# A change to a kernel

A Trainium2 kernel in Tile. Each change is traced through the code before it is run; then its result is given, and at the end why.

## The inputs

From the reference program:

~~~python
D_MODEL = 1024
BATCH = 1
SEQ = 512
DEPTH = 1
N_MEM = 256
EPS = 1e-6
ML_HEADS = 4
ML_QK_DIM = 128
ML_V_DIM = D_MODEL // ML_HEADS
ML_CHUNK = 64
ML_QK_W = ML_HEADS * ML_QK_DIM
ML_V_W = ML_HEADS * ML_V_DIM
FX_HEADS = 8
FX_HEAD_DIM = D_MODEL // FX_HEADS
FX_BLOCK = 128
FX_W = FX_HEADS * FX_HEAD_DIM
XA_HEADS = 4
XA_HEAD_DIM = D_MODEL // XA_HEADS
N_GROUPS = 4
EXPERTS_PER_GROUP = 8
N_EXPERTS = N_GROUPS * EXPERTS_PER_GROUP
TOP_K = 2
D_EXPERT = D_MODEL // 2
IN_SPLITS = (ML_QK_W, ML_QK_W, ML_V_W, ML_V_W, ML_HEADS, ML_HEADS,
             FX_W, FX_W, FX_W, FX_HEADS, D_MODEL, D_MODEL)
D_IN = 2 * ML_QK_W + 2 * ML_V_W + 2 * ML_HEADS + 3 * FX_W + FX_HEADS + 2 * D_MODEL
kernel_name = 'hybrid_mlstm_fox_hmoe_block'
_drawn_inputs = setup_inputs
def setup_inputs(seed: int = 0) -> dict:
    key = jax.random.key(seed)
    ks = jax.random.split(key, 32)
    f32 = jnp.float32
    L = DEPTH
    def nrm(k, shape, scale):
        return jax.random.normal(k, shape, f32) * scale
    def gain(k, shape):
        return 1.0 + 0.05 * jax.random.normal(k, shape, f32)
    return {
        'x': nrm(ks[0], (BATCH, SEQ, D_MODEL), 1.0),
        'mem': nrm(ks[1], (BATCH, N_MEM, D_MODEL), 1.0),
        'g_mix': gain(ks[2], (L, D_MODEL)),
        'w_in': nrm(ks[3], (L, D_MODEL, D_IN), D_MODEL ** -0.5),
        'b_ml_i': nrm(ks[4], (L, ML_HEADS), 0.1),
        'b_ml_f': jnp.linspace(3.0, 6.0, ML_HEADS, dtype=f32) + nrm(ks[5], (L, ML_HEADS), 0.1),
        'b_fx_f': jnp.linspace(1.0, 5.0, FX_HEADS, dtype=f32) + nrm(ks[6], (L, FX_HEADS), 0.1),
        'b_gate_ml': nrm(ks[7], (L, D_MODEL), 0.02),
        'b_gate_fx': nrm(ks[8], (L, D_MODEL), 0.02),
        'g_ml_head': gain(ks[9], (L, ML_V_W)),
        'w_proj_ml': nrm(ks[10], (L, ML_V_W, D_MODEL), ML_V_W ** -0.5),
        'w_proj_fx': nrm(ks[11], (L, FX_W, D_MODEL), FX_W ** -0.5),
        'w_out': nrm(ks[12], (L, D_MODEL, D_MODEL), D_MODEL ** -0.5),
        'g_xq': gain(ks[13], (L, D_MODEL)),
        'g_xmem': gain(ks[14], (L, D_MODEL)),
        'w_xq': nrm(ks[15], (L, D_MODEL, D_MODEL), D_MODEL ** -0.5),
        'w_xkv': nrm(ks[16], (L, D_MODEL, 2 * D_MODEL), D_MODEL ** -0.5),
        'w_xo': nrm(ks[17], (L, D_MODEL, D_MODEL), D_MODEL ** -0.5),
        'g_moe': gain(ks[18], (L, D_MODEL)),
        'w_rg': nrm(ks[19], (L, D_MODEL, N_GROUPS), D_MODEL ** -0.5),
        'b_rg': nrm(ks[20], (L, N_GROUPS), 0.01),
        'w_re': nrm(ks[21], (L, D_MODEL, N_EXPERTS), D_MODEL ** -0.5),
        'b_re': nrm(ks[22], (L, N_EXPERTS), 0.01),
        'w_gate': nrm(ks[23], (L, N_EXPERTS, D_MODEL, D_EXPERT), D_MODEL ** -0.5),
        'w_up': nrm(ks[24], (L, N_EXPERTS, D_MODEL, D_EXPERT), D_MODEL ** -0.5),
        'w_down': nrm(ks[25], (L, N_EXPERTS, D_EXPERT, D_MODEL), D_EXPERT ** -0.5),
        'g_final': gain(ks[26], (D_MODEL,)),
    }
def setup_inputs(seed=0):
    import zlib
    import numpy as np
    out = dict(_drawn_inputs(seed))
    spreads = {}
    factors = {'b_ml_i': 64.0,
     'b_gate_ml': 5.953,
     'b_gate_fx': 6.421,
     'g_xq': 3.392,
     'g_xmem': 4.158,
     'b_rg': 39.07,
     'b_re': 34.312,
     'g_moe': 3.833}
    for name, (base, spread) in spreads.items():
        noise = np.random.default_rng([zlib.crc32(name.encode()), seed]).standard_normal(out[name].shape)
        drawn = base * np.exp(spread * noise) if base else spread * noise
        out[name] = jnp.asarray(drawn.astype(out[name].dtype))
    for name, factor in factors.items():
        out[name] = (out[name] * factor).astype(out[name].dtype)
    return out
~~~

## The kernel

This version passes the check below. Parts that the changes do not touch are left out, as marked.

~~~python
from contextlib import ExitStack
import numpy as np
import concourse.bass as bass
import concourse.tile as tile
from concourse import bacc, bass_utils, mybir
from concourse.masks import make_identity
F32 = mybir.dt.float32
F32R = mybir.dt.float32r
BF = mybir.dt.bfloat16
F16 = mybir.dt.float16
I32 = mybir.dt.int32
U32 = mybir.dt.uint32
AF = mybir.ActivationFunctionType
OP = mybir.AluOpType
AX = mybir.AxisListType
PSUM = bass.MemoryType.PSUM
P = 128
T = 512
NB = T // P
D = 1024
KB = D // P
EPS = 1e-6
XS = 1024.0
FAR = 1.0e6
BIG = 1.0e30
ML_H, ML_DK, ML_DV = 4, 128, 256
FX_H, FX_D = 8, 128
XA_H, XA_D = 4, 256
N_MEM = 256
NG, EPG, NE = 4, 8, 32
DE = 512
CAP = 64
NPAIR = NE // 2
MAXOV = 16
# ... lines 35 to 41 stand in the diff
C_GML, C_GFX = 6160, 7184
class Ctx:
    pass
def emit(ctx, tc, a):
    nc = tc.nc
    V, S, G, TE, SP = nc.vector, nc.scalar, nc.gpsimd, nc.tensor, nc.sync
    consts = ctx.enter_context(tc.tile_pool(name="consts", bufs=1))
    dram = ctx.enter_context(tc.tile_pool(name="dram", bufs=1, space=bass.MemoryType.DRAM))
    accp = ctx.enter_context(tc.tile_pool(name="accp", bufs=4, space=PSUM))
    attp = ctx.enter_context(tc.tile_pool(name="attp", bufs=2, space=PSUM))
    small = ctx.enter_context(tc.tile_pool(name="small", bufs=8))
    def acc():
        return accp.tile([P, 512], F32, name="acc", tag="acc")
    def pss():
        return attp.tile([P, 512], F32, name="pss", tag="s")
    def pso():
        return attp.tile([P, 512], F32, name="pso", tag="o")
    def left(name, bufs=1):
        return tc.tile_pool(name=name, bufs=bufs, side="left", reuse_waits="tile")
    def right(name, bufs=1):
# ... lines 62 to 68 stand in the diff
    V.memset(mhalf, -0.5)
    zc = consts.tile([P, P], F32, name="zc")
    V.memset(zc, 0.0)
    onec = consts.tile([P, 8], F32, name="onec")
    V.memset(onec, 1.0)
    def rpow(v, n=1, p=P):
        r = small.tile([P, n], F32, name="rpow", tag="rpow")
        G.tensor_tensor(r[:p], v, mhalf[:p, 0:1].to_broadcast([p, n]), op=OP.pow)
        return r
    def mm3(out, ah, al, bh, bl, start, stop, **kw):
        TE.matmul(out, ah, bh, start=start, stop=False, **kw)
        TE.matmul(out, ah, bl, start=False, stop=False, **kw)
        TE.matmul(out, al, bh, start=False, stop=stop, **kw)
    wp = None
    wx = []
    def load_w(src, k0, nk, c0, n):
        i = wx[0] if wx else -1
        if wx:
            wx[0] += 1
        pool, nb = (wx[1], 3) if i == 0 else (wp, 3)
# ... lines 89 to 95 stand in the diff
            h = wp.tile([P, 1024], F32R, name="wh", tag="wh", bufs=2)
            l = wp.tile([P, 1024], F32R, name="wl", tag="wl", bufs=2)
        S.activation(h, raw, AF.Copy)
        V.tensor_sub(l, raw, h.bitcast(F32))
        return h.rearrange("p (j n) -> p j n", j=nk), l.rearrange("p (j n) -> p j n", j=nk)
    def drain(g):
        for _ in g:
            pass
    def proj_cols_g(src, c0, hh, hl, ntok, evac):
        ps = [acc(), acc()]
        for k0 in range(0, KB, 4):
            wh, wl = load_w(src, k0, 4, c0, 256)
            for c in range(2):
                for j in range(4):
                    kb = k0 + j
# ... lines 111 to 115 left out
    def proj_cols(*args):
        drain(proj_cols_g(*args))
    class Rows:
        def __init__(self, src, c0, hh, hl, nb, evac):
            self.a = src, c0, hh, hl, nb, evac
            self.ps = [acc() for _ in range(nb // 2)]
        def load(self, k0):
            return load_w(self.a[0], k0, 4, self.a[1], 256)
        def block(self, k0, w, tb):
            _, _, hh, hl, _, _ = self.a
            o = self.ps[tb // 2][:, (tb % 2) * 256:(tb % 2 + 1) * 256]
            ts = slice(tb * P, (tb + 1) * P)
            for j in range(4):
                kb = k0 + j
                mm3(o, hh[kb][:, ts], hl[kb][:, ts], w[0][:, j], w[1][:, j], kb == 0 and tb % 2 == 0,
                    kb == KB - 1 and tb % 2 == 1, skip_group_check=True)
                yield
        def half(self, k0):
            w = self.load(k0)
            for tb in range(self.a[4]):
                yield from self.block(k0, w, tb)
        def done(self):
            for b in range(self.a[4] // 2):
                self.a[5](2 * b, 2, self.ps[b].rearrange("p (b n) -> p b n", b=2))
        def loads(self):
            self.ws = [self.load(k0) for k0 in (0, 4)]
        def of_block(self, tb):
            for h in range(2):
                yield from self.block(4 * h, self.ws[h], tb)
            self.a[5](tb, 1, self.ps[tb // 2].rearrange("p (b n) -> p b n", b=2)[:, tb % 2:tb % 2 + 1])
    def proj_rows(*args):
        r = Rows(*args)
        drain(r.half(0))
        drain(r.half(4))
        r.done()
    def split(h, l, src, scale=None):
        if scale is None:
            S.activation(h, src, AF.Copy)
# ... lines 154 to 157 left out
    def rstd_of(src, pool, n=D):
        junk = pool.tile([P, n], F32, name="junk", tag="junk")
        ss = small.tile([P, 1], F32, name="ss", tag="ss")
        S.activation(junk, src, AF.Square, accum_out=ss)
# ... lines 162 to 168 left out
    def norm_t(src, gb, pool, hh, hl, tb):
# ... lines 170 to 172 left out
        for j0 in range(0, KB, 4):
            pt = pss()
            for j in range(4):
                TE.transpose(pt[:, j * P:(j + 1) * P], xn[:, (j0 + j) * P:(j0 + j + 1) * P], ident)
            ptv = pt.rearrange("p (j t) -> p j t", j=4)
# ... lines 178 to 180 left out
    wp = ctx.enter_context(left("wp"))
# ... lines 182 to 189 left out
    with left("px") as px:
        xts = []
        for tb in range(NB):
            xts.append(px.tile([P, D], F32, name="xt", tag="xt", bufs=4))
# ... lines 194 to 196 left out
        for tb in range(NB):
# ... lines 198 to 204 left out
    def transpose_rows(dst, rows, n):
        pt = pss()
# ... lines 207 to 212 left out
    def gates():
        with left("pg") as pg:
# ... lines 215 to 228 left out
            cs = pg.tile([12, T], F32, name="cs")
# ... lines 230 to 244 left out
    at = s_at.enter_context(left("at"))
# ... lines 246 to 254 left out
    def qk_evac(store, scale=None):
        def f(c, ps):
            h = at.tile([P, T], F32R, name="qkh", tag="qkh" + store[0], bufs=3)
            l = at.tile([P, T], F32R, name="qkl", tag="qkl" + store[0], bufs=3)
            split(h, l, ps, scale)
            store[1].append((h, l))
# ... lines 261 to 295 left out
    def ml_head(hd, q, k, v, th):
# ... lines 297 to 314 left out
        for tb in range(NB):
# ... lines 316 to 323 left out
            ss = small.tile([P, 1], F32, name="hss", tag="hss")
# ... lines 325 to 334 left out
        for c in range(2):
            pt = pso()
# ... lines 337 to 351 left out
    def fx_head(hd, q, k, v, v0):
        bc = bc_row(4 + hd)
        ph, pl = ptile()
        for tb in range(NB):
# ... lines 356 to 371 left out
            pt = pso()
# ... lines 373 to 377 left out
        for sb in range(NB):
            b0 = 4 * sb if sb < 3 else 11
            b1 = 3 * sb + 4
# ... lines 381 to 407 left out
    def done_ml(nb, th, ps):
        V.scalar_tensor_tensor(A[nb], th, 1.0, ps, op0=OP.add, op1=OP.mult)
# ... lines 410 to 418 left out
    x1p = ctx.enter_context(left("x1p"))
    X1a = x1p.tile([P, NB, D], F32, name="x1")
    X1 = [X1a[:, tb] for tb in range(NB)]
    for tb in range(NB):
        SP.dma_start(X1[tb], a["x"][tb * P:(tb + 1) * P, :])
    s_mg = ExitStack()
    mgp = s_mg.enter_context(left("mg"))
    MG = [(mgp.tile([P, T], F32R, name=f"mgh{i}"), mgp.tile([P, T], F32R, name=f"mgl{i}"))
          for i in range(KB)]
    def done_fx(nb, th, ps):
        V.scalar_tensor_tensor(th, th, 1.0, ps, op0=OP.add, op1=OP.mult)
# ... lines 430 to 434 left out
    r2 = ExitStack()
    kvp = r2.enter_context(right("kv"))
    KT = [(kvp.tile([P, N_MEM], F32R, name=f"kth{i}"), kvp.tile([P, N_MEM], F32R, name=f"ktl{i}"))
          for i in range(KB)]
    VM = (kvp.tile([P, 2, D], F32R, name="vmh"), kvp.tile([P, 2, D], F32R, name="vml"))
    def resid_rows(src, hs, hl_, c):
        def ev(tb, n, ps):
            x = X1a[:, tb:tb + n, c * 256:(c + 1) * 256]
            V.tensor_add(x, x, ps)
        return Rows(src, c * 256, hs, hl_, NB, ev)
    xnp = r2.enter_context(right("xn"))
    XH = xnp.tile([P, KB, T], F32R, name="XH")
    XL = xnp.tile([P, KB, T], F32R, name="XL")
# ... lines 448 to 452 left out
    for b in range(2):
        mt = mp.tile([P, D], F32, name="mt", tag="mt", bufs=1)
        SP.dma_start(mt, a["mem"][b * P:(b + 1) * P, :])
        norm_t(mt, gxm, mp, MH, ML, b)
    mh = [MH[:, k] for k in range(KB)]
    mlo = [ML[:, k] for k in range(KB)]
    for c in range(4):
        rw = resid_rows(a["w_out"], [m[0] for m in MG], [m[1] for m in MG], c)
        if c < 3:
            drain(rw.half(0))
            drain(rw.half(4))
            rw.done()
        else:
            rw.loads()
# ... lines 467 to 473 stand in the diff
          for i in range(KB)]
    with right("xq") as xq:
        gxq = bcast_vec(xq, a["g_xq"], "gxq")
        for tb in range(NB):
            norm_t(X1[tb], gxq, xq, XH, XL, tb)
    for c in range(4):
        def ek(i, ps, c=c):
            split(KT[2 * c + i][0], KT[2 * c + i][1], ps)
        proj_cols(a["w_xkv"], c * 256, mh, mlo, N_MEM, ek)
    for c in range(4):
        def ev(b, n, ps, c=c):
            split(VM[0][:, b:b + n, c * 256:(c + 1) * 256], VM[1][:, b:b + n, c * 256:(c + 1) * 256], ps)
        proj_rows(a["w_xkv"], D + c * 256, mh, mlo, 2, ev)
    sm_.close()
    xh = [XH[:, k] for k in range(KB)]
    xl = [XL[:, k] for k in range(KB)]
    oth, otl = [o[0] for o in OT], [o[1] for o in OT]
    sc = XA_D ** -0.5
    with right("xa") as xa, tc.manual_schedule(engines={mybir.EngineType.PE}):
        PTX = [(xa.tile([P, 2, T], F32R, name=f"pxh{i}"), xa.tile([P, 2, T], F32R, name=f"pxl{i}"))
               for i in range(2)]
        def q_proj(hd, qs):
            def eq(i, ps):
# ... lines 497 to 499 left out
                qs.append((h, l))
            return proj_cols_g(a["w_xq"], hd * 256, xh, xl, T, eq)
        def xa_head(hd, qs, fill):
            ph, pl = PTX[hd % 2]
            pts = [pso(), pso()]
            ws = {}
            def scores(tb):
                ts = slice(tb * P, (tb + 1) * P)
                s = pss()
# ... lines 509 to 511 left out
                mx = small.tile([P, 1], F32, name="mx", tag="mx")
                V.reduce_max(mx, s[:, :N_MEM], axis=AX.X)
                V.tensor_scalar(mx, mx, -sc, None, op0=OP.mult)
                sm = small.tile([P, 1], F32, name="sm", tag="sm")
                w = xa.tile([P, N_MEM], F32, name="xw", tag="xw", bufs=3)
                S.activation(w, s[:, :N_MEM], AF.Exp, bias=mx[:, 0:1], scale=sc, accum_out=sm)
                V.reciprocal(sm, sm)
                V.tensor_scalar(w, w, sm[:, 0:1], None, op0=OP.mult)
                ws[tb] = w
            def turn(tb):
                for m in range(2):
                    TE.transpose(pts[m][:, tb * P:(tb + 1) * P], ws[tb][:, m * P:(m + 1) * P], ident)
            scores(0)
            scores(1)
            fill(3)
            turn(0)
            scores(2)
            fill(3)
            turn(1)
            scores(3)
            fill(3)
            turn(2)
            fill(3)
            turn(3)
            for m in range(2):
                split(ph[:, m], pl[:, m], pts[m])
            fill(99)
            for c in range(2):
                o = pss()
                cs = slice(hd * 256 + c * P, hd * 256 + (c + 1) * P)
                for m in range(2):
                    mm3(o, VM[0][:, m, cs], VM[1][:, m, cs], ph[:, m], pl[:, m], m == 0, m == 1)
                split(OT[2 * hd + c][0], OT[2 * hd + c][1], o)
        qs = []
        drain(q_proj(0, qs))
        rows_o = []
        for hd in range(XA_H):
# ... lines 549 to 551 left out
            else:
                def first_halves():
                    for c in range(2):
                        rows_o.append(resid_rows(a["w_xo"], oth, otl, c))
                        yield from rows_o[c].half(0)
                g, per = first_halves(), 2
            def fill(n, g=g, per=per):
                for _ in range(n * per):
                    if next(g, "end") == "end":
                        return
            xa_head(hd, qs, fill)
            qs = nq
        for rw in rows_o:
            drain(rw.half(4))
            rw.done()
    r2.close()
# ... lines 568 to 605 stand in the diff
    G.iota(c.iot, pattern=[[1, T]], base=0, channel_multiplier=0, allow_small_or_imprecise_dtypes=True)
    c.iot64 = rc.tile([P, P], F32, name="iot64")
    G.iota(c.iot64.rearrange("p (a b) -> p a b", a=2), pattern=[[0, 2], [1, 64]], base=0, channel_multiplier=0,
           allow_small_or_imprecise_dtypes=True)
    c.tokn = rc.tile([P, NB], F32, name="tokn")
    G.iota(c.tokn, pattern=[[P, NB]], base=-2 * T, channel_multiplier=1, allow_small_or_imprecise_dtypes=True)
    c.wparts = rc.tile([P, NB, 2, 3], BF, name="wparts")
    c.onesb = rc.tile([P, P], BF, name="onesb")
    V.memset(c.onesb, 1.0)
    c.before = rc.tile([P, P], BF, name="before")
    G.affine_select(c.before, c.onesb, pattern=[[1, P]], compare_op=OP.is_gt, fill=0.0, base=0,
                    channel_multiplier=-1)
    c.Eb = rc.tile([P, NB, 2, NE], BF, name="eb")
    c.Ab = rc.tile([P, NB, NE], BF, name="ab")
    c.rk = rc.tile([P, NB, 2], F32, name="rk")
    c.R = rc.tile([P, NB, 2, P], F16, name="R")
    c.wf = rc.tile([P, NB, 2], F32, name="wf")
    c.gs = rc.tile([P, NB], F32, name="gs")
    c.dv = rc.tile([P, NB], F32, name="dv")
    c.pts = []
    c.code = rc.tile([P, NB, NE], F32, name="code")
    c.G0 = rc.tile([P, NB, P], F16, name="G0")
    c.GA = rc.tile([P, NB, P], F16, name="GA")
    c.tokf = rc.tile([P, NPAIR], F32, name="tokf")
    c.wsl = rc.tile([P, NPAIR], F32, name="wsl")
    return c
def moe(ctx, tc, a, X2, dram, small, acc, pss, pso, left, right, ident, rpow, wp, c, mraw):
    nc = tc.nc
    V, S, G, TE, SP = nc.vector, nc.scalar, nc.gpsimd, nc.tensor, nc.sync
    rc, iot, Eb, Ab, rk, tokf, wsl = c.pool, c.iot, c.Eb, c.Ab, c.rk, c.tokf, c.wsl
    c.XN = mraw.tile([P, 2, NB, D], F16, name="xn16", tag="xn16", bufs=1)
    def hits(out, tmp, code, tb, n=P):
        V.tensor_scalar(tmp[:, tb, :n], iot[:, :n], code[:, 0:1], None, op0=OP.is_equal)
        return V.scalar_tensor_tensor(out[:, tb, :n], iot[:, :n], code[:, 1:2], tmp[:, tb, :n],
                                        op0=OP.is_equal, op1=OP.add).ins
# ... lines 641 to 677 stand in the diff
        i8 = rc.tile([P, 2, 2, 8], U32, name="i8", tag="i8", bufs=1)
        for i in range(2):
            V.max(m8[:, i, 0], lg[:, i, 0:8])
        for i in range(2):
            V.max_index(i8[:, i, 0], m8[:, i, 0], lg[:, i, 0:8])
        gi = rc.tile([P, 2, 1], F32, name="gi", tag="gi", bufs=1)
        V.tensor_copy(gi, i8[:, :, 0, 0:1])
        oh = rc.tile([P, 2, NG], F32, name="oh", tag="oh", bufs=1)
        V.tensor_tensor(oh, iot[:, None, :NG].to_broadcast([P, 2, NG]), gi.to_broadcast([P, 2, NG]), op=OP.is_equal)
        ex = rc.tile([P, 2, NG, EPG], F32, name="ex", tag="ex", bufs=1)
        V.tensor_mul(ex, lg[:, :, 8:].rearrange("p i (g e) -> p i g e", g=NG),
                     oh[:, :, :, None].to_broadcast([P, 2, NG, EPG]))
        es = rc.tile([P, 2, EPG], F32, name="es", tag="es", bufs=1)
        V.reduce_sum(es, ex.rearrange("p i g e -> p i e g"), axis=AX.X)
# ... lines 692 to 695 left out
        idf = ids[h] = rc.tile([P, 2, 2], F32, name="idf", tag="idf", bufs=2)
        V.tensor_copy(idf, i8[:, :, 1, 0:2])
        V.scalar_tensor_tensor(idf, gi.to_broadcast([P, 2, 2]), float(EPG), idf, op0=OP.mult, op1=OP.add)
        V.tensor_tensor(Eb[:, bs], iot[:, None, None, :NE].to_broadcast([P, 2, 2, NE]),
                        idf[:, :, :, None].to_broadcast([P, 2, 2, NE]), op=OP.is_equal)
        V.tensor_add(Ab[:, bs], Eb[:, bs, 0], Eb[:, bs, 1])
    def place(h):
        bs, idf = slice(2 * h, 2 * h + 2), ids[h]
        pr = pso()
        for i in range(2):
            tb = 2 * h + i
            for t2 in range(tb + 1):
                TE.matmul(pr[:, i * NE:(i + 1) * NE], c.before if t2 == tb else c.onesb, Ab[:, t2],
                          start=t2 == 0, stop=t2 == tb)
        jk = rc.tile([P, 2, 2, NE], F32, name="jk", tag="jk", bufs=1)
        V.tensor_mul(jk, Eb[:, bs], pr[:, :2 * NE].rearrange("p (i e) -> p i e", i=2)[:, :, None, :]
                     .to_broadcast([P, 2, 2, NE]))
        V.reduce_sum(rk[:, bs], jk, axis=AX.X)
        cd = rc.tile([P, 2, 2], F32, name="cd", tag="cd", bufs=1)
        V.tensor_scalar(cd, rk[:, bs], CAP - 0.5, FAR, op0=OP.is_gt, op1=OP.mult)
# ... lines 716 to 722 stand in the diff
        rf = small.tile([P, 2, 2], F32, name="rf", tag="rf")
        V.tensor_scalar(rf, rk[:, bs], -FAR, None, op0=OP.add)
        V.tensor_mul(jk, Eb[:, bs], rf[:, :, :, None].to_broadcast([P, 2, 2, NE]))
        V.scalar_tensor_tensor(c.code[:, bs], jk[:, :, 0], FAR, jk[:, :, 1], op0=OP.add, op1=OP.add)
        Vj = rc.tile([P, 2, 2, NE], F16, name="Vj", tag="Vj", bufs=1)
        V.tensor_tensor(c.R[:, bs], c.iot64[:, None, None, :].to_broadcast([P, 2, 2, P]),
                        rk[:, bs, :, None].to_broadcast([P, 2, 2, P]), op=OP.is_equal)
        if not slots:
            slots.append(acc())
        for i in range(2):
            tb = 2 * h + i
            V.tensor_scalar(Vj[:, i], Eb[:, tb], c.tokn[:, tb:tb + 1], None, op0=OP.mult)
            for j in range(2):
                TE.matmul(slots[0][:, :NE], c.R[:, tb, j], Vj[:, i, j], start=(tb == 0 and j == 0),
                          stop=(tb == NB - 1 and j == 1))
# ... lines 738 to 749 stand in the diff
    def first(h):
        if not c.pts:
            c.pts += [pss(), pss()]
        for g, pt in enumerate(c.pts):
            for i in range(4):
                for j in range(4):
# ... lines 756 to 763 stand in the diff
    def __init__(self, *args):
        self.args = args
        (self.ctx, self.tc, self.a, _, _, _, _, _, _, _, self.right, _, _, self.wp, _, self.mraw) = args
        self.mr2 = None
        self.got = {}
        self.order = []
        for p in range(NPAIR):
            e0, e1 = 2 * p, 2 * p + 1
            for w0, w1 in ((0, 1), (1, 0)):
                for h in range(2):
                    self.order += [(e0, w0, h), (e1, w1, h)]
                if w0 == 0 and p:
# ... lines 776 to 786 left out
    def piece(self, src, w, h, kind):
        r, n = ((4, DE), (4, DE), (2, D))[w]
        src = src[:, h * r:(h + 1) * r]
        if kind in "mr":
            pool, nb = (self.mraw, NRAW) if kind == "m" else (self.mr2, 2)
            t = pool.tile([P, r, n], F32, name="mw", tag="mw", bufs=nb)
# ... lines 793 to 795 left out
        for i in range(2):
            t = self.wp.tile([P, r // 2, n], F32, name="mw" + kind, tag="w" + kind, bufs=2)
# ... lines 798 to 800 left out
    def load(self, n):
        for self.n in range(self.n, min(n, len(self.order))):
            e, w, h = self.order[self.n]
            self.got[e, w, h] = self.piece(self.source(e, w), w, h, RING[self.n % len(RING)])
            self.n += 1
    def rows(self, e, w):
        return [*self.got[e, w, 0], *self.got[e, w, 1]]
    def run(self):
        self.mr2 = self.ctx.enter_context(self.right("mr2"))
        run_experts(self, *self.args)
def run_experts(ex, ctx, tc, a, X2, dram, small, acc, pss, pso, left, right, ident, rpow, wp, c, mraw):
    nc = tc.nc
    V, S, G, TE, SP = nc.vector, nc.scalar, nc.gpsimd, nc.tensor, nc.sync
    iot, iot64, Eb, Ab, rk, tokf, wsl = c.iot, c.iot64, c.Eb, c.Ab, c.rk, c.tokf, c.wsl
    wf, onesb = c.wf, c.onesb
    sg = ctx.enter_context(left("sg"))
    gfin = sg.tile([P, D], F32, name="gfin")
    G.dma_start(gfin, a["g_final"].to_broadcast([P, D]))
    def weights():
        wpt = c.wparts
        dn = sg.tile([P, NB], F32, name="dn")
        V.scalar_tensor_tensor(dn, c.dv, 1.0, c.gs, op0=OP.add, op1=OP.mult)
# ... lines 823 to 831 left out
        for tb in range(NB):
# ... lines 833 to 846 left out
        for tb in range(NB):
# ... lines 848 to 860 left out
    def stationary(G_, g, n=P, pt=None):
        st = sg.tile([P, 4, n], F32, name="st", tag="st", bufs=4)
        if pt is None:
            pt = pss()
            for j in range(4):
                for i in range(2 * NB):
                    TE.matmul(pt[:, j * n:(j + 1) * n], c.XN[:, i % 2, i // 2, (4 * g + j) * P:(4 * g + j + 1) * P],
                              G_[:, i // 2, :n], start=i == 0, stop=i == 2 * NB - 1)
        V.tensor_mul(st, pt[:, :4 * n].rearrange("p (j t) -> p j t", j=4),
                     c.gsc[:, 4 * g:4 * g + 4, None].to_broadcast([P, 4, n]))
        return st
    def slots_of(p):
        G_ = sg.tile([P, NB, P], F16, name="G", tag="G", bufs=2)
        for tb in range(NB):
            for i in range(2):
                e = 2 * p + i
                G.tensor_scalar(G_[:, tb, i * 64:i * 64 + 64], iot[:, :64], c.code[:, tb, e:e + 1], None,
                                op0=OP.is_equal)
        return G_
    def half(h):
        return slice(h * CAP, (h + 1) * CAP)
    def gate_up(sts, ws, ps):
        for ph in range(2):
            for k in range(KB):
                for h, w in enumerate(ws):
                    i = (ph + h) % 2
                    TE.matmul(ps[i][half(h)], sts[k // 4][:, k % 4, half(h)], w[i][k], start=k == 0, stop=k == KB - 1)
                yield
    def act(ps, r):
        gl = sg.tile([P, DE], F32, name="gl", tag="gl", bufs=1)
        ul = sg.tile([P, DE], F32, name="ul", tag="ul", bufs=1)
        S.activation(gl[:r], ps[0][:r], AF.Silu)
        V.tensor_mul(ul[:r], ps[1][:r], gl[:r])
        return ul
    def turned(ul, r):
        pt = pss()
        for j in range(4):
            TE.transpose(pt[:, j * r:(j + 1) * r], ul[:r, j::4], ident[:r, :r])
        hT = sg.tile([P, 4, r], F32, name="hT", tag="hT", bufs=1)
        S.activation(hT, pt[:, :4 * r].rearrange("p (j t) -> p j t", j=4), AF.Copy)
        return hT
    def down(hT, ws, o):
        for j in range(4):
            for x in range(2):
                for h, w in enumerate(ws):
                    n = (x + h) % 2
                    TE.matmul(o[n][half(h)], hT[:, j, half(h)], w[j][:, n * 512:(n + 1) * 512],
                              start=j == 0, stop=j == 3)
                yield
    def weigh(o, wcol, k=P):
        yh = wp.tile([P, D], F32R, name="yh", tag="wraw", bufs=3)
        yl = wp.tile([P, D], F32R, name="yl", tag="wraw", bufs=3)
        for n in range(2):
            c = slice(n * 512, (n + 1) * 512)
            S.activation(yh[:k, c], o[n][:k], AF.Copy, scale=wcol)
            V.scalar_tensor_tensor(yl[:k, c], o[n][:k], wcol, yh[:k, c].bitcast(F32), op0=OP.mult, op1=OP.subtract)
        return yh, yl
    def places(tokcol, k=P):
        C = sg.tile([P, T], F32R, name="C", tag="C", bufs=2)
        G.tensor_scalar(C[:k], iot[:k], tokcol, None, op0=OP.is_equal)
        return C
    def combine(yh, yl, C, k=P, banks=(pss, pso)):
        for tb in range(NB):
            ts = slice(tb * P, (tb + 1) * P)
            for n in range(2):
                c = slice(n * 512, (n + 1) * 512)
                o = banks[tb % len(banks)]()
                TE.matmul(o, C[:k, ts], yh[:k, c], start=True, stop=False)
                TE.matmul(o, C[:k, ts], yl[:k, c], start=False, stop=True)
                V.tensor_add(X2[tb][:, c], X2[tb][:, c], o)
                yield
    def advance(g, n=99):
        for _ in range(n):
            if g is None or next(g, "end") == "end":
# ... lines 935 to 941 stand in the diff
            ps = [acc(), acc()]
            gu = gate_up(sts, [(ex.rows(e, 0), ex.rows(e, 1)) for e in es], ps)
            if p + 1 < NPAIR:
                G_ = slots_of(p + 1)
            C = places(tokf[:, p:p + 1])
            advance(gu, 4)
            cb = None
            if before:
                hT = turned(before[0], P)
            advance(gu, 4)
            if before:
                o = [pso(), pso()]
# ... lines 954 to 961 left out
            if p + 1 < NPAIR:
                nst.append(stationary(G_, 0))
# ... lines 964 to 966 left out
            if p + 1 < NPAIR:
                nst.append(stationary(G_, 1))
            advance(cb, 4)
            before = act(ps, P), es, C
            sts = nst
        hT = turned(before[0], P)
        o = [pso(), pso()]
        advance(down(hT, [ex.rows(e, 2) for e in before[1]], o))
        C = before[2]
# ... lines 976 to 978 left out
    with tc.If(n_ov > 0):
        with left("ov") as ov:
# ... lines 981 to 984 left out
            for tb in range(NB):
                for j in range(2):
                    jk = ov.tile([P, NE], F32, name="ojk", tag="ojk", bufs=2)
                    bs = small.tile([P, 1], F32, name="obs", tag="obs")
                    V.scalar_tensor_tensor(jk, base, 1.0, Eb[:, tb, j], op0=OP.mult, op1=OP.mult, accum_out=bs)
                    r1 = rk[:, tb, j:j + 1]
                    q = small.tile([P, 1], F32, name="oq", tag="oq")
                    V.tensor_scalar(q, r1, CAP - 0.5, None, op0=OP.is_gt)
                    for k in range(2, T // CAP):
                        V.scalar_tensor_tensor(q, r1, k * CAP - 0.5, q, op0=OP.is_gt, op1=OP.add)
                    rr = small.tile([P, 1], F32, name="orr", tag="orr")
                    V.scalar_tensor_tensor(rr, q, -float(CAP), r1, op0=OP.mult, op1=OP.add)
                    ok = small.tile([P, 1], F32, name="ook", tag="ook")
                    V.tensor_scalar(ok, q, 0.5, None, op0=OP.is_gt)
                    n1 = small.tile([P, 1], F32, name="on1", tag="on1")
                    V.scalar_tensor_tensor(n1, q, -1.0, bs, op0=OP.add, op1=OP.add)
# ... lines 1001 to 1006 left out
                    N1 = ov.tile([P, MAXOV], BF, name="oN", tag="oN", bufs=2)
# ... lines 1008 to 1013 left out
                    first, last = tb + j == 0, tb + j == NB
# ... lines 1015 to 1023 left out
            le = ov.tile([P, MAXOV, NE], BF, name="ole")
            V.tensor_tensor(le, inc[:, None, :].to_broadcast([P, MAXOV, NE]),
                            iot[:, :MAXOV, None].to_broadcast([P, MAXOV, NE]), op=OP.is_le)
            ef = ov.tile([P, MAXOV], F32, name="oef")
            V.reduce_sum(ef, le, axis=AX.X)
# ... lines 1029 to 1031 left out
            with tc.For_i(0, n_ov, 1) as it:
                e = nc.values_load(ei[0:1, bass.ds(it, 1)], min_val=0, max_val=NE - 1,
                                   engines=[mybir.EngineType.SP])
                ws = [sum((ex.piece(ex.source(e, w, True), w, h, "m") for h in range(2)), []) for w in range(3)]
# ... lines 1036 to 1038 left out
                for tb in range(NB):
                    c.hits(c.G0, c.GA, ocode[:, tb], tb, CAP)
                V.tensor_scalar(ocode, ocode, -float(CAP), None, op0=OP.add)
                ps = [acc(), acc()]
                advance(gate_up([stationary(c.G0, g, CAP) for g in range(2)], [ws[:2]], ps))
                hT = turned(act(ps, CAP), CAP)
                o = [acc(), acc()]
                advance(down(hT, [ws[2]], o))
                yy = weigh(o, tk[:, 1:2], CAP)
                advance(combine(*yy, places(tk[:, 0:1], CAP), CAP, (pss,)))
    cb = combine(*weigh(o_last, wsl[:, NPAIR - 1:NPAIR]), C, banks=(acc,))
    ss = small.tile([P, NB], F32, name="fss", tag="fss")
    for tb in range(NB):
        advance(cb, 2)
        junk = wp.tile([P, D], F32, name="fj", tag="wh", bufs=2)
        S.activation(junk, X2[tb], AF.Square, accum_out=ss[:, tb:tb + 1])
        v = small.tile([P, 1], F32, name="vv", tag="vv")
        G.tensor_scalar(v, ss[:, tb:tb + 1], 1.0 / D, EPS, op0=OP.mult, op1=OP.add)
        r = rpow(v)
        V.scalar_tensor_tensor(X2[tb], X2[tb], r[:, 0:1], gfin, op0=OP.mult, op1=OP.mult)
        SP.dma_start(a["out"][tb * P:(tb + 1) * P, :], X2[tb])
_NAMES = ["x", "mem", "g_mix", "w_in", "w_gates", "gbias", "vecs", "w_proj_ml", "w_proj_fx",
          "w_out", "g_xq", "g_xmem", "w_xq", "w_xkv", "w_xo", "w_r", "b_r", "w_gate", "w_up",
          "w_down", "g_final"]
def kernel(x, mem, g_mix, w_in, b_ml_i, b_ml_f, b_fx_f, b_gate_ml, b_gate_fx, g_ml_head, w_proj_ml,
           w_proj_fx, w_out, g_xq, g_xmem, w_xq, w_xkv, w_xo, g_moe, w_rg, b_rg, w_re, b_re, w_gate,
           w_up, w_down, g_final):
    f = lambda v: np.asarray(v)
    col = lambda v: f(v).reshape(KB, P).T
    w_in = f(w_in)[0]
    wg = np.zeros((D, 36), np.float32)
    wg[:, 0:4] = w_in[:, 3076:3080]
    wg[:, 4:12] = w_in[:, 6152:6160]
    wg[:, 32:36] = w_in[:, 3072:3076]
    gb = np.zeros((36, 1), np.float32)
    gb[0:4, 0] = f(b_ml_f)[0]
    gb[4:12, 0] = f(b_fx_f)[0]
    gb[32:36, 0] = f(b_ml_i)[0]
    wr = np.concatenate([f(w_rg)[0], np.zeros((D, 8 - NG), np.float32), f(w_re)[0]], axis=1)
# ... lines 1078 to 1088 stand in the diff
    }
    arrs = {k: np.ascontiguousarray(v) for k, v in arrs.items()}
    nc = bacc.Bacc("TRN2", target_bir_lowering=False, num_devices=1)
    aps = {}
    for n in _NAMES:
        aps[n] = nc.dram_tensor(n, arrs[n].shape, F32, kind="ExternalInput").ap()
    aps["out"] = nc.dram_tensor("out", (T, D), F32, kind="ExternalOutput").ap()
    with tile.TileContext(nc, schedule_with_timeline_sim=True) as tc, ExitStack() as ctx:
        emit(ctx, tc, aps)
    r = bass_utils.run_bass_kernel_spmd(nc, [arrs], core_ids=[0])
    return np.asarray(r.results[0]["out"]).reshape(1, T, D)
~~~

## The check

Each version is built for the chip and then run in the instruction-level simulator with its race detector on. The run must end, and the outputs must be finite and agree with the reference within bounds. A version can fail by a data race, a semaphore race, a deadlock, NaN or inf, wrong values, a read of memory that it has not written, or a refusal by the build. The simulator fills memory that was never written with NaN and refuses most reads of bytes that still belong to an earlier tile. Tile gives a tile its slot at its first write; tiles of one tag take their slots in the order in which the code first writes them, while other ready work may be reordered; a deadlock over slots is found when the kernel is built. The race detector takes semaphore waits and drains, with what follows from them, as order. Queue order serves between TensorE's matmuls and transposes, except in the row-tile case below; on another engine it does not order a compute instruction's write after an earlier compute instruction's read, whatever the distance. It also counts as data races, when nothing orders them, two engines on one PSUM bank and 32-partition quadrant, reads included; two matmuls from different row tiles of one tiling mode into one bank and quadrant; and two Pool instructions in which different Q7 cores both read or both write the same 16 partitions, the cores being counted from each operand's start partition. A wait on an engine's compute instruction covers its earlier compute instructions. Most reads of SBUF or PSUM bytes last written under another tensor's name are refused, padding included.

## Change 1, to the kernel above

~~~diff
--- before.py
+++ after.py
@@ -35,7 +35,8 @@
 NRAW = 10
 RING = "m m m m m m m m m h l r r m".split()
 NAHEAD = 11
-ROUT = "w0 w1 T0 w2 T1 w34 L0 T2 w3 L1 T3 C0 X0 X1 L2 L3 C1 K0 X2 X3 K1 G0 G1 N0 N1"
+ROUT = ("a0 a1 t00 a2 t01 l00 a3 t02 l01 b0 t03 l02 v b1 l03 b2 b3 e s0 s1 w0 t10 t11 s2 w1 l10 l11 t12 t13 s3 r0 w2 l12 "
+        "l13 r1 t20 X0 w3 r2 t21 l20 g0 X1 r3 t22 l21 g1 C0 t23 l22 l23 K0 g2 g3 C1 X2 K1 X3 G0 G1")
 NR = 8 + NE
 C_MLQ, C_MLK, C_MLV, C_MLO = 0, 512, 1024, 2048
 C_FXQ, C_FXK, C_FXV = 3080, 4104, 5128
@@ -62,7 +63,7 @@
         return tc.tile_pool(name=name, bufs=bufs, side="right", reuse_waits="tile")
     ident = consts.tile([P, P], F32, name="ident")
     make_identity(nc, ident)
-    colsv = consts.tile([P, 32], F32, name="colsv")
+    colsv = consts.tile([P, 40], F32, name="colsv")
     gbias = consts.tile([36, 1], F32, name="gbias")
     hb = consts.tile([P, 16], F32, name="hb")
     mhalf = consts.tile([P, 1], F32, name="mhalf")
@@ -89,7 +90,7 @@
         raw = pool.tile([P, 1024], F32, name="wraw", tag="wraw", bufs=nb)
         SP.dma_start(raw.rearrange("p (j n) -> p j n", j=nk),
                      src[k0 * P:(k0 + nk) * P, c0:c0 + n].rearrange("(j p) n -> p j n", p=P))
-        if i == 3:
+        if i == 2:
             h = wx[1].tile([P, 1024], F32R, name="wh", tag="wraw", bufs=3)
             l = wx[1].tile([P, 1024], F32R, name="wl", tag="wraw", bufs=3)
         else:
@@ -467,7 +468,7 @@
             for tb in range(NB):
                 drain(rw.of_block(tb))
     s_mg.close()
-    rt_ = router_consts(ctx, nc, a, left, colsv[:, 24:32])
+    rt_ = router_consts(ctx, nc, a, left, colsv[:, 24:40])
     s_ot = ExitStack()
     otp = s_ot.enter_context(left("ot"))
     OT = [(otp.tile([P, T], F32R, name=f"oth{i}"), otp.tile([P, T], F32R, name=f"otl{i}"))
@@ -568,38 +569,36 @@
     mraw = ctx.enter_context(right("mraw"))
     wx[:] = [0, s_ot.enter_context(left("wx"))]
     router, experts = moe(ctx, tc, a, X1, dram, small, acc, pss, pso, left, right, ident, rpow, wp, rt_, mraw)
-    rw = resid_rows(a["w_xo"], oth, otl, 2)
-    drain(rw.half(0))
-    drain(rw.half(4))
-    rw.done()
-    rw = resid_rows(a["w_xo"], oth, otl, 3)
-    rw.loads()
-    experts.load(NAHEAD)
-    with tc.manual_schedule(engines={mybir.EngineType.PE}):
-        fill = [rw.of_block(tb) for tb in range(NB)]
-        def go(g, n=99):
-            for _ in range(n):
-                if next(g, "end") == "end":
-                    return
+    rw2, rw3 = (resid_rows(a["w_xo"], oth, otl, c) for c in (2, 3))
+    with tc.manual_schedule(engines={mybir.EngineType.PE, mybir.EngineType.DVE, mybir.EngineType.Activation}):
+        rw2.loads()
+        rw3.ws = [rw3.load(0)]
+        experts.load(9)
         for w in ROUT.split():
-            if w[0] == "w":
-                go(fill[int(w[1])], int(w[2:] or 99))
-            elif w[0] == "N":
-                with tc.issue_after(router[-1].after_v):
-                    router["N"](int(w[1]))
+            n = [int(x) for x in w[1:]]
+            if w[0] in "ab":
+                drain(rw2.block(4 * "ab".index(w[0]), rw2.ws["ab".index(w[0])], n[0]))
+            elif w == "e":
+                rw2.done()
+            elif w == "v":
+                rw3.ws.append(rw3.load(4))
+                experts.load(NAHEAD)
+            elif w[0] == "w":
+                drain(rw3.of_block(n[0]))
             else:
-                router[w[0]](int(w[1]))
+                router[w[0]](*n)
     s_ot.close()
     experts.run()
 def router_consts(ctx, nc, a, left, gcol):
     V, S, G, TE, SP = nc.vector, nc.scalar, nc.gpsimd, nc.tensor, nc.sync
     c = Ctx()
     rc = c.pool = ctx.enter_context(left("rc"))
-    c.gsc = rc.tile([P, KB], F32, name="gsc")
-    V.tensor_scalar(c.gsc, gcol, 1.0 / XS, None, op0=OP.mult)
+    gs2 = rc.tile([P, 2, KB], F32, name="gsc")
+    V.tensor_scalar(gs2, gcol.rearrange("p (a j) -> p a j", a=2), 1.0 / XS, None, op0=OP.mult)
+    c.gsc = gs2[:, 0]
     c.wr = rc.tile([P, KB, NR], F32, name="wr")
     SP.dma_start(c.wr, a["w_r"])
-    V.tensor_mul(c.wr, c.wr, c.gsc[:, :, None].to_broadcast([P, KB, NR]))
+    V.tensor_mul(c.wr, c.wr, gs2[:, 1, :, None].to_broadcast([P, KB, NR]))
     c.br = rc.tile([P, NR], F32, name="br")
     G.dma_start(c.br, a["b_r"].to_broadcast([P, NR]))
     c.iot = rc.tile([P, T], F32, name="iot")
@@ -641,37 +640,53 @@
     c.hits = hits
     slots, tTs = [], []
     sq, lgs, m8s, ids = {}, {}, {}, {}
-    def turn(tb):
+    ss = rc.tile([P, NB, 2], F32, name="ss")
+    READY = ((0, 4), (4, 6), (6, 8))
+    def turned(stage, tb):
         if not tTs:
-            tTs.append(mraw.tile([P, 2, KB, P], F32, name="rsc", tag="mw", bufs=NRAW))
-        tT = tTs[0][:, tb % 2]
-        for j0 in range(0, KB, 4):
-            pt = pss()
-            for j in range(4):
-                TE.transpose(pt[:, j * P:(j + 1) * P], X2[tb][:, j0 + j::KB], ident)
-            ptv = pt.rearrange("p (j t) -> p j t", j=4)
-            if j0 == 0:
-                S.activation(tT[:, j0:j0 + 4], ptv, AF.Copy)
-            else:
-                V.tensor_copy(tT[:, j0:j0 + 4], ptv)
-        ss = small.tile([P, 1], F32, name="ss", tag="ss")
-        S.activation(c.XN[:, 0, tb].bitcast(BF), X2[tb], AF.Square, accum_out=ss)
+            tTs.append(mraw.tile([P, 4, 4, P], F32, name="rsc", tag="mw", bufs=NRAW))
+        k0, k1 = READY[stage]
+        if stage == 0:
+            return tTs[0][:, tb]
+        return tTs[0][:, 2 * stage - 2 + tb // 2, tb % 2 * 2:tb % 2 * 2 + 2]
+    def turn(stage, tb):
+        k0, k1 = READY[stage]
+        n = k1 - k0
+        pt = pss()
+        for j in range(n):
+            TE.transpose(pt[:, j * P:(j + 1) * P], X2[tb][:, (k0 + j) * P:(k0 + j + 1) * P], ident)
+        ptv = pt[:, :n * P].rearrange("p (j t) -> p j t", j=n)
+        if stage == 2:
+            V.tensor_copy(turned(stage, tb), ptv)
+        else:
+            S.activation(turned(stage, tb), ptv, AF.Copy)
+    lp = []
+    def logits(stage, tb):
+        if not lp:
+            lp.append(pso())
+        k0, k1 = READY[stage]
+        for k in range(k0, k1):
+            TE.matmul(lp[0][:, tb * NR:(tb + 1) * NR], turned(stage, tb)[:, k - k0], c.wr[:, k],
+                      start=k == 0 and tb == 0, stop=k == KB - 1 and tb == NB - 1, skip_group_check=True)
+    def squares(tb, cs=slice(0, 6 * P), i=0):
+        S.activation(c.XN[:, 0, tb, cs].bitcast(BF), X2[tb][:, cs], AF.Square, accum_out=ss[:, tb, i:i + 1])
+    def rstd(tb):
+        squares(tb, slice(6 * P, D), 1)
         v = small.tile([P, 1], F32, name="vv", tag="vv")
-        V.tensor_scalar(v, ss, 1.0 / (D * XS * XS), EPS / (XS * XS), op0=OP.mult, op1=OP.add)
+        V.tensor_scalar(v, ss[:, tb, 0:1], ss[:, tb, 1:2], D * EPS, op0=OP.add, op1=OP.add)
+        V.tensor_scalar(v, v, 1.0 / (D * XS * XS), None, op0=OP.mult)
         sq[tb] = rpow(v)
     def parts(tb):
-        xh, xl = (c.XN[:, i, tb].rearrange("p (j q) -> p q j", j=KB) for i in range(2))
-        xv = X2[tb].rearrange("p (q j) -> p q j", j=KB)
-        c.after_s = S.activation(xh, xv, AF.Copy, scale=sq[tb][:, 0:1]).ins
+        xh, xl = (c.XN[:, i, tb].rearrange("p (j q) -> p j q", j=KB) for i in range(2))
+        xv = X2[tb].rearrange("p (q j) -> p j q", j=KB)
+        S.activation(xh, xv, AF.Copy, scale=sq[tb][:, 0:1])
         V.scalar_tensor_tensor(xl, xv, sq[tb][:, 0:1], xh, op0=OP.mult, op1=OP.subtract)
-    def logits(tb):
+    def scaled(tb):
         h, i = tb // 2, tb % 2
         if i == 0:
             lgs[h] = rc.tile([P, 2, NR], F32, name="lg", tag="lg", bufs=2)
-        lp = pso()
-        for k in range(KB):
-            TE.matmul(lp[:, :NR], tTs[0][:, i, k], c.wr[:, k], start=k == 0, stop=k == KB - 1)
-        V.scalar_tensor_tensor(lgs[h][:, i], lp[:, :NR], sq[tb][:, 0:1], c.br, op0=OP.mult, op1=OP.add)
+        V.scalar_tensor_tensor(lgs[h][:, i], lp[0][:, tb * NR:(tb + 1) * NR], sq[tb][:, 0:1], c.br,
+                               op0=OP.mult, op1=OP.add)
     def choose(h):
         lg, bs = lgs[h], slice(2 * h, 2 * h + 2)
         m8 = m8s[h] = rc.tile([P, 2, 2, 8], F32, name="m8", tag="m8", bufs=2)
@@ -716,7 +731,7 @@
         V.tensor_add(cd, cd, rk[:, bs])
         V.scalar_tensor_tensor(cd, idf, float(CAP), cd, op0=OP.mult, op1=OP.add)
         for tb in (2 * h, 2 * h + 1):
-            c.after_v = c.hits(c.G0, c.GA, cd[:, tb % 2], tb)
+            hits(c.G0, c.GA, cd[:, tb % 2], tb)
     def numbers(h):
         bs = slice(2 * h, 2 * h + 2)
         jk = rc.tile([P, 2, 2, NE], F32, name="jk", tag="jk", bufs=1)
@@ -738,12 +753,9 @@
             ngm = small.tile([P, 2], F32, name="ngm", tag="ngm")
             S.activation(ngm, m8s[h][:, i, :, 0], AF.Copy, scale=-1.0)
             ge = rc.tile([P, NG], F32, name="ge", tag="ge", bufs=1)
-            gl_ = S.activation(ge, lgs[h][:, i, :NG], AF.Exp, bias=ngm[:, 0:1], accum_out=c.gs[:, tb:tb + 1])
-            last = S.activation(c.dv[:, tb:tb + 1], m8s[h][:, i, 1, 1:2], AF.Exp, bias=ngm[:, 1:2])
+            S.activation(ge, lgs[h][:, i, :NG], AF.Exp, bias=ngm[:, 0:1], accum_out=c.gs[:, tb:tb + 1])
+            S.activation(c.dv[:, tb:tb + 1], m8s[h][:, i, 1, 1:2], AF.Exp, bias=ngm[:, 1:2])
         if h:
-            warm = small.tile([P, 1], F32, name="warm", tag="warm")
-            with tc.issue_after(gl_.ins), tc.issue_after(last.ins):
-                S.activation(warm, c.gs[:, 0:1], AF.Silu)
             for i in range(2):
                 rw = slice(i * 64, i * 64 + 64)
                 V.tensor_scalar(tokf[rw], slots[0][rw, i:NE:2], 2.0 * T, None, op0=OP.add)
@@ -756,8 +768,8 @@
                     tb, k = 2 * h + i // 2, 4 * g + j
                     TE.matmul(pt[:, j * P:(j + 1) * P], c.XN[:, i % 2, tb, k * P:(k + 1) * P], c.G0[:, tb],
                               start=h + i + j == 0, stop=h == 1 and i + j == 6, skip_group_check=True)
-    router = dict(G=first, T=turn, X=parts, L=logits, C=choose, K=place, N=numbers)
-    router[-1] = c
+    router = dict(G=first, X=parts, C=choose, K=place, t=turn, l=logits, s=squares, r=rstd, g=scaled)
+    c.numbers = numbers
     experts = Experts(ctx, tc, a, X2, dram, small, acc, pss, pso, left, right, ident, rpow, wp, c, mraw)
     return router, experts
 class Experts:
@@ -935,7 +947,10 @@
                 return
     ex.load(len(ex.order))
     with tc.manual_schedule(engines={mybir.EngineType.PE}):
-        sts = [stationary(c.G0, g, pt=c.pts[g]) for g in range(2)]
+        with tc.manual_schedule(engines={mybir.EngineType.DVE, mybir.EngineType.Activation}):
+            sts = [stationary(c.G0, g, pt=c.pts[g]) for g in range(2)]
+            for h in range(2):
+                c.numbers(h)
         before = None
         for p in range(NPAIR):
             es = (2 * p, 2 * p + 1)
@@ -1078,11 +1093,12 @@
     arrs = {
         "x": f(x)[0], "mem": f(mem)[0], "g_mix": f(g_mix), "w_in": w_in,
         "w_gates": wg.reshape(KB, P, 36).transpose(1, 0, 2), "gbias": gb,
-        "vecs": np.concatenate([col(g_ml_head), col(b_gate_ml), col(b_gate_fx), f(g_moe).reshape(P, KB)], axis=1),
+        "vecs": np.concatenate([col(g_ml_head), col(b_gate_ml), col(b_gate_fx), f(g_moe).reshape(P, KB),
+                                col(g_moe)], axis=1),
         "w_proj_ml": f(w_proj_ml)[0], "w_proj_fx": f(w_proj_fx)[0], "w_out": f(w_out)[0],
         "g_xq": f(g_xq), "g_xmem": f(g_xmem), "w_xq": f(w_xq)[0], "w_xkv": f(w_xkv)[0],
         "w_xo": f(w_xo)[0],
-        "w_r": wr.reshape(P, KB, NR),
+        "w_r": wr.reshape(KB, P, NR).transpose(1, 0, 2),
         "b_r": np.concatenate([f(b_rg), np.full((1, 8 - NG), -3.0e38, np.float32), f(b_re)], axis=1),
         "w_gate": f(w_gate)[0], "w_up": f(w_up)[0], "w_down": f(w_down)[0],
         "g_final": f(g_final)[None],
~~~

### Trace

1. Hunks in order.
 - `ROUT`: new token order for the router and the last two `w_xo` column groups.
 - `colsv`: 32 to 40 columns.
 - `load_w`: `h`/`l` go to `wx[1]` at `i == 2` instead of `i == 3` (tags `wraw`, `wh`, `wl`).
 - `router_consts` gets `colsv[:, 24:40]`.
 - Driver: `rw2`/`rw3` (four `acc` banks), a manual schedule over PE, DVE and Activation, `experts.load(9)` then `NAHEAD`.
 - `gs2`: two gain layouts; `wr` is scaled with the second.
 - `turned`, `turn`, `logits`, `squares`, `rstd`, `parts`, `scaled`: tile `rsc` (tag `mw`), one `lp` bank (tag `o`), `ss`.
 - `place` and `numbers`: the hooks and the `warm` Silu go; `numbers` moves into `run_experts`, in a nested manual schedule.
 - Host: `vecs` is 40 wide, `w_r` is re-laid.

2. Feature layout. `w_r` is `wr.reshape(KB, P, NR).transpose(1, 0, 2)`, so `w_r[p,k]` is feature 128k+p. `gs2[:, 1]` comes from colsv columns 32:40, `col(g_moe)`, element [p,k] = g[128k+p]. `turn` transposes `X2[tb][:, (k0 + j) * P:(k0 + j + 1) * P]`, which puts feature 128k+p on partition p. All three agree. `c.gsc = gs2[:, 0]` keeps g[8p+j]. In `parts`, `xh` views XN as `(j q) -> p j q` and `xv` views X2 as `(q j) -> p j q`, so XN[128j+q] = X2[8q+j], the old map in another walk. `stationary` therefore still multiplies the matching gains.

3. Who writes `colsv[:, 32:40]`? `vecs` is 8·5 = 40 columns and `colsv` is 40; the load itself is left out. A whole-tile load covers the new columns. Growth: 32 B each for `colsv`, `gsc` and `ss`, small.

4. `rsc` overlap. Shape [P,4,4,P] F32 is 8192 B, as the old [P,2,8,P] was. Stage 0 uses row tb. Stage 1 uses row tb//2, halves tb%2: tb 0,1 in row 0, tb 2,3 in row 1. Stage 2 uses rows 2 and 3. Does stage 1 destroy unread stage 0 data? `t10` writes row 0, and `l00` stands far earlier; `t12` writes row 1 after `l01`; `t20`, `t21` write row 2 after `l02`; `t22`, `t23` write row 3 after `l03`. Tile adds the WAR waits. `l10`, `l11` read row 0 and `l12`, `l13` row 1, each after its own `t`, and stage 2 never touches those rows. Closed.

5. Are the X2 columns final when read? Stage 0 needs 0:512, from `rows_o` c=0,1, done before `r2.close()`. Stage 1 needs 512:768: `e` runs `rw2.done()`, after b0..b3, and `s0` and `t10` follow it. Stage 2 needs 768:1024: `t20` and `r0` follow `w0`; `t21`, `r1` follow `w1`; `t22`, `r2` follow `w2`; `t23`, `r3` follow `w3`. `squares` defaults to 0:768 and `rstd` adds 768:1024, so each column counts once. v = (ss0+ss1+D·EPS)/(D·XS²), equal to the old expression.

6. The `lp` bank. Four groups share one bank, columns 0:40, 40:80, 80:120, 120:160. `start=k == 0 and tb == 0` is true only in `l00`, first among the `l` tokens. The Trainium skill's PSUM page says a start clears the bits over the bank and the written quadrants, and a later group's first matmul then overwrites its disjoint columns. `l01` to `l03` at k=0 overwrite; `l1x`, `l2x` accumulate; no second start occurs. `scaled` reads tb 0 at `g0` after `l20`, while `l21` is still to write that bank: same bank on two engines, which Tile serializes by bank. The page allows a synchronised read of a partial sum.

7. `rw3` is similar: `of_block(0)` starts bank 0, DVE evacuates columns 0:256, then `of_block(1)` writes 256:512 without start onto cleared bits. In `rw2`, a0 starts bank 0, a1 overwrites the other half, a2 starts bank 1; b0..b3 accumulate; b1 and b3 stop. No clear falls inside a sum.

8. PSUM slots. `acc`: rw2 takes two at a0, a2 and rw3 two at w0, w2: four, bufs 4. `numbers` takes its `slots` bank in `run_experts`, when all four are released by `e` and w0..w3. Tag `o`: `lp` from `l00` to `g3`; K0's `pr` takes the other slot; K1's `pr` comes after K0's reads and after `g3`. Tag `s`: every `t` uses one tile that its copy frees; `c.pts` takes both slots at `G0`, after `t23`, and `stationary` frees them before `numbers` and before the next `pss()`.

9. Weight slots. `i` runs 0,1,2,3: rw2 k0=0, rw2 k0=4, rw3 k0=0, rw3 k0=4. The `wx` pool's `wraw` (3 slots) gets raw of i=0 and h, l of i=2. `wp`'s `wraw` gets raw of 1, 2, 3. `wh` and `wl` (2 slots) get i=0, 1, then 3. Could i=3 deadlock? It needs i=0 released, whose readers are a0..a3; `v` follows `a3` and `b0`. ACT and DVE wait at `v` on PE work earlier in program order; PE's own needs before that (the copies of `t00` to `t02`) are earlier on ACT. No cycle.

10. Expert loads. `load(9)` takes nine `m` pieces of ten `mw` slots; `rsc` takes the tenth at `t00`. `load(11)` at `v` adds an `h` and an `l` piece, presumably tags `wh`, `wl` by `tag="w" + kind`. Those SP transfers wait for i=1 (b3) and i=3 (w3). Does any router step need a later SP transfer? The raw of i=3 is issued earlier in `v`, and no later token issues one. The next `m` piece is index 13, in `ex.load(len(ex.order))`, after `l23`. Closed.

11. Token dependencies at the tail. `X0` follows r0; `g0`: r0, l20; `g1`: r1, l21; C0 follows both; `K0` follows C0; `g2`, `g3` follow l22, l23, r2, r3; C1 then K1; `G0` needs X0, X1, K0; `G1` needs X2, X3, K1. At most three `rpow` tiles are live of eight. The junk squares into `c.XN[:, 0, tb]` precede `parts(tb)`, which writes all of it.

12. Operands. `V.tensor_scalar(v, ss[:, tb, 0:1], ss[:, tb, 1:2], D * EPS, ...)` mixes a [P,1] scalar and an immediate, both fp32. `parts` writes F16 in SBUF. All operands start at partition 0; Pool touches no PSUM. Stage 2 copies on DVE, others on ACT, PSUM to SBUF fp32.

13. Moved `numbers`. It reads `lgs`, `m8s` (bufs 2, no later tile), `ids`, `rk`, `Eb`, all in `rc`, which stays open; nothing from the closed `ot` or `wx`. It writes `c.code`, `tokf`, `c.R`, `c.gs`, `c.dv` before `slots_of(1)` and `places(tokf[...])` in the p loop. `jk` (bufs 1) was last read in `place(1)`. The removed `warm` tile had no reader; `after_s`, `after_v` and `router[-1]` have no printed reader left. Whether left-out lines read them is not shown, nor how nested `manual_schedule` merges its engines; program order has no backward dependency either way.

14. Weighing. No fault follows from the printed lines. The riskiest new access is stage 1's reuse of `rsc` rows 0 and 1, closed by `l00` and `l01` standing before `t10` and `t12`; next is the shared `lp` bank, closed by its single start in `l00`. The residue is the nested schedule and the unseen lines. The forecast is that the version passes.

Verdict before the run: it passes the check (chance of passing: 83 in 100).

### Result

The version passed the check. It also gave the right result on a Trainium2 chip.

## Why change 1 passed

A near version deadlocked:

~~~text
DeadlockException: Deadlock detected!
Tile wh_7217 (needed by I-7219, InstActivation from kernel.py::99) is waiting for a slot of tag 'wh' (without tag= or offset=, a tile's tag is its name) of pool 'wp' (bufs=2); all of that tag's slots are held by wh_7205, wh_7211.
If the tiles on a line above must be live at the same time, raise bufs= for their tag or give some of them another tag.
  line 1109, in kernel: with tile.TileContext(nc, schedule_with_timeline_sim=True) as tc, ExitStack() as ctx:
~~~

From that version to this one:

~~~diff
--- before.py
+++ after.py
@@ -36,6 +36,6 @@
 RING = "m m m m m m m m m h l r r m".split()
 NAHEAD = 11
-ROUT = ("a0 a1 t00 a2 t01 l00 a3 t02 l01 b0 t03 l02 b1 l03 b2 b3 e s0 s1 w0 t10 s2 s3 w1 r0 t11 l10 w2 r1 t20 l11 X0 "
-        "w3 r2 t21 l20 g0 X1 r3 t22 l21 g1 C0 t23 l22 l23 K0 g2 g3 C1 X2 K1 X3 G0 G1")
+ROUT = ("a0 a1 t00 a2 t01 l00 a3 t02 l01 b0 t03 l02 v b1 l03 b2 b3 e s0 s1 w0 t10 t11 s2 w1 l10 l11 t12 t13 s3 r0 w2 l12 "
+        "l13 r1 t20 X0 w3 r2 t21 l20 g0 X1 r3 t22 l21 g1 C0 t23 l22 l23 K0 g2 g3 C1 X2 K1 X3 G0 G1")
 NR = 8 + NE
 C_MLQ, C_MLK, C_MLV, C_MLO = 0, 512, 1024, 2048
@@ -91,5 +91,5 @@
         SP.dma_start(raw.rearrange("p (j n) -> p j n", j=nk),
                      src[k0 * P:(k0 + nk) * P, c0:c0 + n].rearrange("(j p) n -> p j n", p=P))
-        if i == 3:
+        if i == 2:
             h = wx[1].tile([P, 1024], F32R, name="wh", tag="wraw", bufs=3)
             l = wx[1].tile([P, 1024], F32R, name="wl", tag="wraw", bufs=3)
@@ -573,6 +573,6 @@
     with tc.manual_schedule(engines={mybir.EngineType.PE, mybir.EngineType.DVE, mybir.EngineType.Activation}):
         rw2.loads()
-        rw3.loads()
-        experts.load(NAHEAD)
+        rw3.ws = [rw3.load(0)]
+        experts.load(9)
         for w in ROUT.split():
             n = [int(x) for x in w[1:]]
@@ -581,4 +581,7 @@
             elif w == "e":
                 rw2.done()
+            elif w == "v":
+                rw3.ws.append(rw3.load(4))
+                experts.load(NAHEAD)
             elif w[0] == "w":
                 drain(rw3.of_block(n[0]))
~~~

The weak point is the third pair of split weights. Tag `wh` of pool `wp` has `bufs=2`, and rw2's loads (i=0 and 1) fill it until `a0` to `a3` have read the i=0 pair.

In the near version `rw3.loads()` ran before the token loop. With `if i == 3:` redirecting only the fourth load, i=2 asked `wp` for a third `wh`. That fits the message: wh_7217 waits, wh_7205 and wh_7211 hold. I-7219 is then likely that load's `S.activation(h, raw, AF.Copy)`.

The message names no cycle; the code gives it. ACT and PE are both under `manual_schedule`. PE must run `l00` before `a3`. `l00` needs `t00`'s ACT copy, which stands behind I-7219 on ACT, and I-7219 waits for `a3` to free i=0.

Two edits break this together. `if i == 2:` puts i=2's `h` and `l` into `wx`, whose three `wraw` slots take raw 0, h 2 and l 2. Token `v` puts `rw3.load(4)` (i=3, now the third `wh`) after `a3`, `b0` and `l02`. The copies those need, `t00` to `t02`, precede it on ACT, so the wait ends. Either edit alone would still ask for a third `wh` ahead of `t00` (not run).

The trace in hindsight. Step 9 decided it: `wh` gets "i=0, 1, then 3", and at `v` every copy PE needs first is earlier on ACT. That is the true protection, though the `l00`-before-`a3` link is only implied.

Step 13 is false in part: `numbers` reads "`ids`". Its printed body reads `lgs`, `m8s`, `rk`, `Eb` and constants, not `ids`. Step 12's "All operands start at partition 0" is false for the moved `numbers`: with i=1, `tokf[rw]` starts at partition 64. Neither affects the outcome.

Step 3 rested on the left-out `colsv` load. Step 13 left open the nested `manual_schedule` and unseen readers of `after_s` and `after_v`; the pass settles these for this build, and the chip result was separately right.

To carry over. When weight loads are hoisted ahead of work on engines in manual order, count the tiles of each tag live there, and check that the first load beyond `bufs` stands after every copy on its own engine that the slot's last reader needs through another engine.
